# A change to a kernel

A Trainium2 kernel in Tile for eight cores. Each change is traced through the code before it is run; then its result is given, and at the end why.

## The inputs

From the reference program:

~~~python
D_MODEL = 1024
BATCH = 1
SEQ = 1024
DEPTH = 1
N_META = 16
D_MIX = D_MODEL
D_SC = D_MIX // 2
D_CF = D_MIX - D_SC
N_GROUPS_SC = 8
N_GROUPS_CF = 8
SC_WIDTH = 3
CF_WIDTH = 31
D_IN = 3 * D_SC + 2 * D_CF
PEER_HEADS = 8
PEER_N_KEYS = 128
PEER_N_EXPERTS = PEER_N_KEYS * PEER_N_KEYS
PEER_D_KEY = 256
PEER_D_HALF = PEER_D_KEY // 2
PEER_TOPK = 16
PEER_CHUNK = 256
EPS = 1e-6
kernel_name = "hymba_conv_peer_block"
_drawn_inputs = setup_float32
def setup_float32(seed: int = 0) -> dict:
    key = jax.random.key(0)
    ks = jax.random.split(key, 20)
    f32 = jnp.float32
    nrm = lambda k, shape, s: (jax.random.normal(k, shape, f32) * s)
    gain = lambda k, shape: 1.0 + 0.02 * jax.random.normal(k, shape, f32)
    return {
        "x": nrm(ks[0], (BATCH, SEQ, D_MODEL), 1.0),
        "meta_tokens": nrm(ks[1], (N_META, D_MODEL), 1.0),
        "norm_mix_g": gain(ks[2], (DEPTH, D_MODEL)),
        "w_in": nrm(ks[3], (DEPTH, D_MODEL, D_IN), D_MODEL ** -0.5),
        "sc_conv_w": nrm(ks[4], (DEPTH, SC_WIDTH, D_SC), SC_WIDTH ** -0.5),
        "cf_conv_w": nrm(ks[5], (DEPTH, CF_WIDTH, D_CF), CF_WIDTH ** -0.5),
        "cf_conv_b": nrm(ks[6], (DEPTH, D_CF), 0.02),
        "cf_ln_g": gain(ks[7], (DEPTH, D_CF)),
        "cf_ln_b": nrm(ks[8], (DEPTH, D_CF), 0.02),
        "out_norm_g_sc": gain(ks[9], (DEPTH, D_SC)),
        "out_norm_g_cf": gain(ks[10], (DEPTH, D_CF)),
        "w_out": nrm(ks[11], (DEPTH, D_MIX, D_MODEL), D_MIX ** -0.5),
        "norm_ffn_g": gain(ks[12], (DEPTH, D_MODEL)),
        "peer_w_q": nrm(ks[13], (DEPTH, D_MODEL, PEER_HEADS * PEER_D_KEY), D_MODEL ** -0.5),
        "peer_sub_keys": nrm(ks[14], (DEPTH, PEER_HEADS, 2, PEER_N_KEYS, PEER_D_HALF), PEER_D_HALF ** -0.5),
        "peer_u": nrm(ks[15], (DEPTH, PEER_N_EXPERTS, D_MODEL), D_MODEL ** -0.5),
        "peer_v": nrm(ks[16], (DEPTH, PEER_N_EXPERTS, D_MODEL), PEER_HEADS ** -0.5),
        "final_norm_g": gain(ks[17], (D_MODEL,)),
    }
def setup_float32(seed=0):
    import zlib
    import numpy as np
    out = dict(_drawn_inputs(seed))
    spreads = {}
    factors = {'cf_ln_g': 8.695,
     'cf_ln_b': 9.595,
     'out_norm_g_sc': 10.845,
     'out_norm_g_cf': 9.925,
     'norm_ffn_g': 10.172,
     'final_norm_g': 8.335}
    for name, (base, spread) in spreads.items():
        noise = np.random.default_rng([zlib.crc32(name.encode()), seed]).standard_normal(out[name].shape)
        drawn = base * np.exp(spread * noise) if base else spread * noise
        out[name] = __import__('jax').numpy.asarray(drawn.astype(out[name].dtype))
    for name, factor in factors.items():
        out[name] = (out[name] * factor).astype(out[name].dtype)
    return out
def setup_inputs():
    return {k: jnp.asarray(v).astype(jnp.bfloat16) for k, v in setup_float32(0).items()}
~~~

## The kernel

This version passes the check below.

~~~python
from concourse import mybir
import concourse.bass as bass
from concourse.masks import make_identity
from concourse.kernels.custom_comms import mesh
BF = mybir.dt.bfloat16
F32 = mybir.dt.float32
U32 = mybir.dt.uint32
Alu = mybir.AluOpType
Act = mybir.ActivationFunctionType
AX = mybir.AxisListType
CORES = ("core_a", "core_b", "hbm")
G8 = [list(range(8))]
KB = 1024
EPS = 1e-6
NCH = 4
TC = 32
NDG, NDV, NPE = 14, 23, 27
NCAND = 112
def input_shard_spec():
    return {"peer_u": (None, CORES, None), "peer_v": (None, CORES, None)}
def kernel(tc, ins, outs):
    nc = tc.nc
    out = outs[0]
    pid = nc.sync.partition_id()
    order = {mybir.EngineType.PE, mybir.EngineType.Activation, mybir.EngineType.DVE, mybir.EngineType.SP,
             mybir.EngineType.Pool}
    with (
        tc.manual_schedule(engines=order),
        tc.sbuf_pool(name="small", bufs=1) as sm,
        tc.sbuf_pool(name="big", bufs=1) as big,
        tc.psum_pool(name="psum", bufs=1) as pp,
    ):
        def S(shape, dt, name, bufs=1):
            return sm.tile(shape, dt, name=name, bufs=bufs)
        def B(shape, dt, name, kb):
            return big.tile(shape, dt, name=name, offset=int(kb * KB))
        def MM(name="mm"):
            return pp.tile([128, 512], F32, name=name, tag="mm", bufs=4)
        def TP(name="tp"):
            return pp.tile([128, 8, 128], BF, name=name, tag="tp", bufs=2)
        def CV(name="cv"):
            return pp.tile([128, 512], F32, name=name, tag="cv", bufs=2)
        xo = S([128, 1024], BF, "xo")
        nc.sync.dma_start(out=xo[:], in_=ins["x"][0, bass.ds(pid * 128, 128), :])
        warm = B([128, 512], BF, "warm", 106)
        nc.vector.memset(warm[:], 0.0)
        ha = B([32, 1024], BF, "ha", 122)
        hb = B([32, 1024], BF, "hb", 124)
        nc.vector.memset(ha[:], 0.0)
        nc.vector.memset(hb[:], 0.0)
        nc.sync.dma_start(out=ha[:], in_=ins["x"][0, bass.ds((pid * 128 + 992) % 1024, 32), :],
                          cond=pid > 0, bounds_check="skip_entire_dma")
        nc.sync.dma_start(out=hb[16:32, :], in_=ins["meta_tokens"][:, :],
                          cond=pid < 1, bounds_check="skip_entire_dma")
        vec1 = B([8, 128], BF, "vec1", 126)
        nc.scalar.dma_start(out=vec1[:], in_=ins["norm_mix_g"][0].rearrange("(a b) -> a b", b=128))
        cfw = B([124, 128], BF, "cfw", 126.5)
        nc.scalar.dma_start(out=cfw[:], in_=ins["cf_conv_w"][0].rearrange("k (a b) -> (k a) b", b=128))
        scw = B([12, 128], BF, "scw", 127)
        nc.scalar.dma_start(out=scw[:], in_=ins["sc_conv_w"][0].rearrange("k (a b) -> (k a) b", b=128))
        g4 = B([4, 256], BF, "g4", 129)
        nc.scalar.dma_start(out=g4[:], in_=ins["final_norm_g"][:].rearrange("(q f) -> q f", q=4))
        vec2 = B([20, 128], BF, "vec2", 126.25)
        Win = {}
        for i, g0 in enumerate((2048, 1536, 1024, 0, 512)):
            Win[g0] = B([128, 8, 512], BF, f"Win{i}", 8 * i)
            nc.sync.dma_start(out=Win[g0][:], in_=ins["w_in"][0, :, g0:g0 + 512].rearrange("(k p) c -> p k c", p=128))
            if i == 1:
                lng = B([128, 512], BF, "lng", 130)
                lnb = B([128, 512], BF, "lnb", 131)
                nc.sync.dma_start(out=lng[:], in_=ins["cf_ln_g"][0:1, :].broadcast_to([128, 512]))
                nc.sync.dma_start(out=lnb[:], in_=ins["cf_ln_b"][0:1, :].broadcast_to([128, 512]))
                nc.sync.dma_start(out=vec2[16:20, :], in_=ins["cf_conv_b"][0].rearrange("(a b) -> a b", b=128))
                nc.sync.dma_start(out=vec2[0:4, :], in_=ins["out_norm_g_sc"][0].rearrange("(a b) -> a b", b=128))
                nc.sync.dma_start(out=vec2[4:8, :], in_=ins["out_norm_g_cf"][0].rearrange("(a b) -> a b", b=128))
                nc.sync.dma_start(out=vec2[8:16, :], in_=ins["norm_ffn_g"][0].rearrange("(a b) -> a b", b=128))
        Wout = B([128, 8, 1024], BF, "Wout", 74)
        nc.sync.dma_start(out=Wout[:, 4:8], in_=ins["w_out"][0, 512:1024, :].rearrange("(k p) c -> p k c", p=128))
        nc.sync.dma_start(out=Wout[:, 0:4], in_=ins["w_out"][0, 0:512, :].rearrange("(k p) c -> p k c", p=128))
        un = []
        for blk in range(16):
            un.append(B([128, 1024], BF, f"un{blk}", 2 * blk))
            nc.sync.dma_start(out=un[blk][:], in_=ins["peer_u"][0, blk * 128:(blk + 1) * 128, :])
        ident = S([128, 128], BF, "ident")
        make_identity(nc, ident[:])
        mhalf = S([128, 1], F32, "mhalf")
        nc.gpsimd.memset(mhalf[:], -0.5)
        eps1 = S([128, 1], F32, "eps1")
        nc.gpsimd.memset(eps1[:], EPS)
        eps4 = S([128, 1], F32, "eps4")
        nc.gpsimd.memset(eps4[:], 4 * EPS)
        io16 = S([128, 16, 16], BF, "io16")
        nc.gpsimd.iota(io16[:], pattern=[[1, 16], [0, 16]], base=0, channel_multiplier=0, allow_small_or_imprecise_dtypes=True)
        ioE = S([128, 128, 16], BF, "ioE")
        nc.gpsimd.iota(ioE[:], pattern=[[1, 128], [0, 16]], base=0, channel_multiplier=0, allow_small_or_imprecise_dtypes=True)
        def rstd_of(ms, p0, p1, name, eps):
            t = S([128, 1], F32, name + "m")
            r = S([128, 1], F32, name + "r")
            nc.gpsimd.tensor_tensor(out=t[p0:p1, :], in0=ms, in1=eps[p0:p1, :], op=Alu.add)
            nc.gpsimd.tensor_tensor(out=r[p0:p1, :], in0=t[p0:p1, :], in1=mhalf[p0:p1, :], op=Alu.pow)
            return r
        E4 = B([4, 32, 4], BF, "E4", 128.5)
        nc.vector.tensor_copy(out=E4[:], in_=ident[0:4, 0:4].unsqueeze(1).broadcast_to([4, 32, 4]))
        E32 = B([32, 32, 4], BF, "E32", 128.75)
        nc.vector.tensor_copy(out=E32[:], in_=ident[0:32, 0:32].unsqueeze(2).broadcast_to([32, 32, 4]))
        vT = S([128, 28], F32, "vT")
        wT = S([128, 136], F32, "wT")
        def busy(n):
            pw = MM("pw")
            for _ in range(n):
                nc.tensor.matmul(pw[:], lhsT=warm[:, 0:128], rhs=warm[:], start=True, stop=True)
        busy(4)
        t0 = TP()
        nc.tensor.transpose(t0[:, 0, 0:8], vec1[:], ident[0:8, 0:8])
        nc.tensor.transpose(t0[:, 1, 0:124], cfw[:], ident[0:124, 0:124])
        nc.tensor.transpose(t0[:, 2, 0:12], scw[:], ident[0:12, 0:12])
        nc.vector.tensor_copy(out=vT[:, 0:8], in_=t0[:, 0, 0:8])
        junk = B([128, 1024], F32, "junk", 146)
        ssx = S([128, 1], F32, "ssx")
        nc.scalar.activation(out=junk[:], in_=xo[:], func=Act.Square, scale=1.0 / 32, accum_out=ssx[:])
        halo = B([32, 1024], BF, "halo", 132)
        nc.vector.tensor_tensor(out=halo[:], in0=ha[:], in1=hb[:], op=Alu.add)
        ssh = S([128, 1], F32, "ssh")
        junk2 = B([32, 1024], F32, "junk2", 142)
        nc.vector.scalar_tensor_tensor(out=junk2[:], in0=halo[:], scalar=1.0 / 1024, in1=halo[:], op0=Alu.mult, op1=Alu.mult,
                                       accum_out=ssh[0:32, :])
        same = S([128, 128], F32, "same")
        psm = CV("psm")
        nc.tensor.matmul(psm[:, 0:128], lhsT=E32[:].rearrange("p a b -> p (a b)"), rhs=E32[:].rearrange("p a b -> p (a b)"), start=True, stop=True)
        nc.scalar.copy(out=same[:], in_=psm[:, 0:128])
        gq = S([128, 256], BF, "gq")
        pgq = CV("pgq")
        nc.tensor.matmul(pgq[:, 0:256], lhsT=E4[:].rearrange("p a b -> p (a b)"), rhs=g4[:], start=True, stop=True)
        nc.scalar.copy(out=gq[:], in_=pgq[:, 0:256])
        busy(5)
        rx = rstd_of(ssx[:], 0, 128, "rx", eps1)
        nc.scalar.mul(out=wT[:, 0:124], in_=t0[:, 1, 0:124], mul=0.5)
        nc.scalar.copy(out=wT[:, 124:136], in_=t0[:, 2, 0:12])
        xn = B([128, 1024], BF, "xn", 134)
        hn = B([32, 1024], BF, "hn", 136)
        for a in range(2):
            nc.vector.tensor_scalar(out=xn[:, a * 512:(a + 1) * 512], in0=xo[:, a * 512:(a + 1) * 512], scalar1=rx[:], scalar2=None, op0=Alu.mult)
        rh = rstd_of(ssh[0:32, :], 0, 32, "rh", eps1)
        nc.scalar.mul(out=hn[:], in_=halo[:], mul=rh[0:32, :])
        hnT = B([128, 8, 160], BF, "hnT", 138)
        t1 = [TP("t1"), pp.tile([128, 8, 128], BF, name="t1", tag="cv", bufs=2)]
        gmix = vT[:, 0:8].unsqueeze(2)
        for a in range(2):
            for k in range(4):
                nc.tensor.transpose(t1[a][:, k, :], xn[:, (4 * a + k) * 128:(4 * a + k + 1) * 128], ident[:])
            nc.vector.tensor_tensor(out=hnT[:, 4 * a:4 * a + 4, 32:160], in0=t1[a][:, 0:4], in1=gmix[:, 4 * a:4 * a + 4].broadcast_to([128, 4, 128]), op=Alu.mult)
        busy(1)
        t2 = TP("t2")
        for k in range(8):
            nc.tensor.transpose(t2[:, k, 0:32], hn[:, k * 128:(k + 1) * 128], ident[0:32, 0:32])
        nc.vector.tensor_tensor(out=hnT[:, :, 0:32], in0=t2[:, :, 0:32], in1=gmix.broadcast_to([128, 8, 32]), op=Alu.mult)
        busy(1)
        diag = B([128, 4 * NPE + 12, 128], BF, "diag", 40)
        dcf = diag[:, 0:4 * NPE, :].rearrange("p (j c) n -> p j c n", c=4)
        wcf = wT[:, 0:124].rearrange("p (j c) -> p j c", c=4)
        def pool_taps(o, w, n):
            nc.gpsimd.affine_select(out=o, in_=w.unsqueeze(2).broadcast_to([128, n, 128]), pattern=[[0, n], [1, 128]],
                                    compare_op=Alu.is_equal, fill=0.0, base=0, channel_multiplier=-1)
        for ct in range(4):
            pool_taps(dcf[:, 0:NDG, ct, :], wcf[:, 0:NDG, ct], NDG)
        pool_taps(diag[:, 4 * NPE:, :], wT[:, 124:136], 12)
        def dve_taps(ct):
            for j in range(NDG, NDV):
                nc.vector.tensor_scalar(out=dcf[:, j, ct, :], in0=ident[:], scalar1=wcf[:, j, ct:ct + 1], scalar2=None, op0=Alu.mult)
        def act_taps(ct):
            for j in range(NDV, NPE):
                nc.scalar.mul(out=dcf[:, j, ct, :], in_=ident[:], mul=wcf[:, j, ct:ct + 1])
        def proj(col, cts, t0=0):
            n = 160 - t0
            ps = MM("pj")
            for i, ct in enumerate(cts):
                for k in range(8):
                    nc.tensor.matmul(ps[:, i * n:(i + 1) * n], lhsT=Win[col][:, k, ct * 128: ct * 128 + 128],
                                     rhs=hnT[:, k, t0:], start=k == 0, stop=k == 7)
            return ps
        UT = [B([128, 4, 8, 128], BF, f"UT{g}", 90 + 8 * g) for g in range(4)]
        def load_T(blk, eng, bank="tp", later=False):
            t7 = pp.tile([128, 8, 128], BF, name="t7", tag=bank, bufs={"tp": 2, "mm": 4, "cv": 2}[bank])
            for k in range(8):
                nc.tensor.transpose(t7[:, k, :], un[blk][:, k * 128:(k + 1) * 128], ident[:])
            def evac():
                (nc.scalar.copy if eng == "a" else nc.vector.tensor_copy)(out=UT[blk // 4][:, blk % 4], in_=t7[:])
            if later:
                return evac
            evac()
        ucf = B([128, 4, 160], BF, "ucf", 141)
        usc = B([128, 4, 130], BF, "usc", 143)
        pg, th = [], []
        act_taps(0)
        for half in range(2):
            pg.append(proj(2048, (2 * half, 2 * half + 1)))
            th.append(B([128, 320], F32, f"th{half}", 146 + 2 * half))
            nc.scalar.activation(out=th[half][:], in_=pg[half][:, 0:320], func=Act.Tanh, scale=0.5)
            act_taps(1 + half)
        act_taps(3)
        t0b = TP()
        nc.tensor.transpose(t0b[:, 0, 0:20], vec2[:], ident[0:20, 0:20])
        nc.scalar.copy(out=vT[:, 8:28], in_=t0b[:, 0, 0:20])
        pa = [proj(1536, (2 * half, 2 * half + 1)) for half in range(2)]
        def gate_cf(half):
            nc.vector.scalar_tensor_tensor(out=ucf[:, 2 * half:2 * half + 2, :].rearrange("p a b -> p (a b)"), in0=th[half][:],
                                           scalar=1.0, in1=pa[half][:, 0:320], op0=Alu.add, op1=Alu.mult)
        dve_taps(0)
        dve_taps(1)
        gate_cf(0)
        dve_taps(2)
        acc = B([128, 4, 128], F32, "acc", 122)
        accb = B([128, 4, 128], BF, "accb", 124)
        gate_cf(1)
        dve_taps(3)
        for j in range(NPE, 31):
            for ct in range(4):
                src = ucf[:, ct, 2 + j:130 + j]
                if j == NPE:
                    nc.vector.tensor_scalar(out=acc[:, ct, :], in0=src, scalar1=wcf[:, j, ct:ct + 1], scalar2=vT[:, 24 + ct:25 + ct],
                                            op0=Alu.mult, op1=Alu.add)
                else:
                    o = accb if j == 30 else acc
                    nc.vector.scalar_tensor_tensor(out=o[:, ct, :], in0=src, scalar=wcf[:, j, ct:ct + 1], in1=acc[:, ct, :],
                                                   op0=Alu.mult, op1=Alu.add)
        pcf = CV("pcf")
        for ct in range(4):
            for j in range(NPE):
                nc.tensor.matmul(pcf[:, ct * 128:(ct + 1) * 128], lhsT=ucf[:, ct, 2 + j:130 + j], rhs=diag[:, j * 4 + ct, :],
                                 start=ct + j == 0, stop=False)
        for ct in range(4):
            nc.tensor.matmul(pcf[:, ct * 128:(ct + 1) * 128], lhsT=accb[:, ct, :], rhs=ident[:], start=False, stop=ct == 3)
        bst = S([128, 6], F32, "bst")
        bag = S([128, 2], F32, "bag")
        nc.vector.bn_stats(out=bst[:], in_=pcf[:])
        nc.vector.bn_aggr(out=bag[:], in_=bst[:])
        rln = rstd_of(bag[:, 1:2], 0, 128, "rln", eps1)
        z = B([128, 512], F32, "z", 162)
        nc.vector.tensor_scalar(out=z[:], in0=pcf[:], scalar1=bag[:, 0:1], scalar2=rln[:], op0=Alu.subtract, op1=Alu.mult)
        nc.vector.tensor_tensor(out=z[:], in0=z[:], in1=lng[:], op=Alu.mult)
        nc.vector.tensor_tensor(out=z[:], in0=z[:], in1=lnb[:], op=Alu.add)
        cgs = []
        for half in range(2):
            cts = (2 * half, 2 * half + 1)
            pc = proj(1024, cts, 30)
            cgs.append(B([128, 260], F32, f"cgs{half}", 150 + 2 * half))
            nc.scalar.copy(out=cgs[half][:], in_=pc[:, 0:260])
            px = proj(0, cts, 30)
            if half == 0:
                tz = B([128, 512], F32, "tz", 164)
                nc.scalar.activation(out=tz[:], in_=z[:], func=Act.Tanh, scale=0.5)
            nc.vector.tensor_tensor(out=usc[:, 2 * half:2 * half + 2, :].rearrange("p a b -> p (a b)"), in0=cgs[half][:],
                                    in1=px[:, 0:260], op=Alu.mult)
            if half == 0:
                nc.vector.scalar_tensor_tensor(out=z[:], in0=tz[:], scalar=1.0, in1=z[:], op0=Alu.add, op1=Alu.mult)
                scf = S([128, 1], F32, "scf")
        yn = B([128, 1024], BF, "yn", 160)
        nc.scalar.activation(out=tz[:], in_=z[:], func=Act.Square, scale=512.0 ** -0.5, accum_out=scf[:])
        rcf = rstd_of(scf[:], 0, 128, "rcf", eps4)
        nc.vector.tensor_scalar(out=yn[:, 512:1024], in0=z[:], scalar1=rcf[:], scalar2=None, op0=Alu.mult)
        pbg = MM("pbg")
        for k in range(8):
            nc.tensor.matmul(pbg[:], lhsT=hnT[:, k, 32:160], rhs=Win[512][:, k, :], start=k == 0, stop=k == 7)
        bgs = B([128, 512], F32, "bgs", 156)
        nc.scalar.copy(out=bgs[:], in_=pbg[:])
        psc = CV("psc")
        for ct in range(4):
            for j in range(3):
                nc.tensor.matmul(psc[:, ct * 128:(ct + 1) * 128], lhsT=usc[:, ct, j:128 + j],
                                 rhs=diag[:, (NPE + j) * 4 + ct, :], start=j == 0, stop=j == 2)
        ysc = B([128, 512], F32, "ysc", 158)
        nc.vector.tensor_tensor(out=ysc[:], in0=bgs[:], in1=psc[:], op=Alu.mult)
        ssc = S([128, 1], F32, "ssc")
        nc.scalar.activation(out=bgs[:], in_=ysc[:], func=Act.Square, scale=512.0 ** -0.5, accum_out=ssc[:])
        yT = B([128, 8, 128], BF, "yT", 166)
        def y_T(hf):
            t3 = TP()
            for k in range(4):
                nc.tensor.transpose(t3[:, k, :], yn[:, (4 * hf + k) * 128:(4 * hf + k + 1) * 128], ident[:])
            nc.vector.tensor_tensor(out=yT[:, 4 * hf:4 * hf + 4, :], in0=t3[:, 0:4, :],
                                    in1=vT[:, 8 + 4 * hf:12 + 4 * hf].unsqueeze(2).broadcast_to([128, 4, 128]), op=Alu.mult)
        load_T(0, "a", "mm")
        y_T(1)
        load_T(1, "a", "mm")
        rsc = rstd_of(ssc[:], 0, 128, "rsc", eps1)
        nc.vector.tensor_scalar(out=yn[:, 0:512], in0=ysc[:], scalar1=rsc[:], scalar2=None, op0=Alu.mult)
        h = S([128, 1024], F32, "h")
        ph = [MM("ph0"), MM("ph1")]
        for k in range(4, 8):
            for hf in range(2):
                nc.tensor.matmul(ph[hf][:], lhsT=yT[:, k, :], rhs=Wout[:, k, hf * 512:(hf + 1) * 512], start=k == 4, stop=False)
        y_T(0)
        load_T(2, "v", "cv")
        ss2 = S([128, 2], F32, "ss2")
        junk3 = B([128, 1024], F32, "junk3", 146)
        for hf in range(2):
            for k in range(4):
                nc.tensor.matmul(ph[hf][:], lhsT=yT[:, k, :], rhs=Wout[:, k, hf * 512:(hf + 1) * 512], start=False, stop=k == 3)
            nc.vector.tensor_tensor(out=h[:, hf * 512:(hf + 1) * 512], in0=xo[:, hf * 512:(hf + 1) * 512], in1=ph[hf][:], op=Alu.add)
            nc.scalar.activation(out=junk3[:, hf * 512:(hf + 1) * 512], in_=h[:, hf * 512:(hf + 1) * 512], func=Act.Square,
                                 scale=1.0 / 32, accum_out=ss2[:, hf:hf + 1])
        ss2s = S([128, 1], F32, "ss2s")
        nc.vector.tensor_scalar(out=ss2s[:], in0=ss2[:, 0:1], scalar1=EPS, scalar2=None, op0=Alu.add)
        r2 = rstd_of(ss2[:, 1:2], 0, 128, "r2", ss2s)
        h2 = B([128, 1024], BF, "h2", 168)
        load_T(3, "a", "cv")
        load_T(4, "v", "tp")
        nc.scalar.mul(out=h2[:, 512:1024], in_=h[:, 512:1024], mul=r2[:])
        nc.vector.tensor_scalar(out=h2[:, 0:512], in0=h[:, 0:512], scalar1=r2[:], scalar2=None, op0=Alu.mult)
        ev = [load_T(5, "a", "mm", True), load_T(6, "v", "mm", True)]
        h2T = S([128, 2, 8, 64], BF, "h2T")
        t4 = TP()
        for k in range(8):
            nc.tensor.transpose(t4[:, k, :], h2[:, k * 128:(k + 1) * 128], ident[:])
        for a in range(2):
            nc.vector.tensor_tensor(out=h2T[:, a], in0=t4[:, :, 64 * a:64 * a + 64], in1=vT[:, 16:24].unsqueeze(2).broadcast_to([128, 8, 64]), op=Alu.mult)
        for e in ev:
            e()
        Wq = [None] * 4
        Wq[0] = B([128, 8, 512], BF, "Wq0", 0)
        nc.sync.dma_start(out=Wq[0][:], in_=ins["peer_w_q"][0, :, 0:512].rearrange("(k p) c -> p k c", p=128))
        hall = [B([128, 8, 8, 64], BF, f"hall{a}", 40 + 8 * a) for a in range(2)]
        with tc.collective(replica_groups=G8, shared_outs=[hall[0][:], hall[1][:]], sems=2) as cc:
            for a in range(2):
                cc.remote_dma_broadcast_einops(hall[a][:].rearrange("p r k t -> p r (k t)"), h2T[:, a].rearrange("p k t -> p (k t)"),
                                               remote_sem=cc.sems[a], repeat="R p f -> S p R f")
            for a in range(2):
                cc.wait_inc(cc.sems[a], 16, acquire=[hall[a][:]])
        token = S([1, 1], F32, "token")
        gate = nc.gpsimd.memset(token[:], 0.0)
        V = [None] * 4
        knat = B([128, 16, 128], BF, "knat", 122)
        d = nc.sync.dma_start(out=knat[:], in_=ins["peer_sub_keys"][0].rearrange("h s n d -> n (h s) d"))
        tc.add_manual_dep(d.ins, gate.ins.name, mybir.DependencyInfo(mybir.DependencyClass.Sync, mybir.DependencyReason.DATA))
        def load_Wq(g):
            Wq[g] = B([128, 8, 512], BF, f"Wq{g}", 8 * g)
            return nc.sync.dma_start(out=Wq[g][:], in_=ins["peer_w_q"][0, :, g * 512:(g + 1) * 512].rearrange("(k p) c -> p k c", p=128))
        def load_V(g):
            V[g] = B([128, 4, 1024], BF, f"V{g}", 122 + 8 * g)
            nc.sync.dma_start(out=V[g][:], in_=ins["peer_v"][0, g * 512:(g + 1) * 512, :].rearrange("(b p) d -> p b d", p=128))
        gfin = S([128, 1024], BF, "gfin")
        for blk in range(7, 16):
            load_T(blk, "av"[blk % 2], ("tp", "cv", "mm")[blk % 3])
        for g in range(1, 4):
            load_Wq(g)
        for g in range(1, 4):
            load_V(g)
        nc.sync.dma_start(out=gfin[:], in_=ins["final_norm_g"][:].unsqueeze(0).broadcast_to([128, 1024]))
        acts = [B([128, 8, 8, 128], BF, "act0", 56), B([128, 8, 8, 128], BF, "act1", 154)]
        def up(blk, hf):
            pu = MM("pu")
            for k in range(8):
                nc.tensor.matmul(pu[:], lhsT=UT[blk // 4][:, blk % 4, k, :], rhs=hall[hf][:, :, k, :],
                                 start=k == 0, stop=k == 7)
            nc.scalar.activation(out=acts[blk // 8][:, blk % 8, :, 64 * hf:64 * hf + 64], in_=pu[:].rearrange("p (a b) -> p a b", b=64),
                                 func=Act.Gelu_apprx_tanh)
        s = B([128, 16, 128], F32, "s", 32)
        v = S([128, 8, 2, 16], F32, "v")
        idx = S([128, 8, 2, 16], U32, "idx")
        nxt = [(0, 0), (1, 0), (2, 0), (0, 1), (1, 1), (2, 1)] + [(b, hf) for b in range(3, 16) for hf in range(2)]
        for g in range(4):
            pq = MM("pq")
            for i in range(4):
                for k in range(8):
                    nc.tensor.matmul(pq[:, i * 128:(i + 1) * 128], lhsT=Wq[g][:, k, i * 128:(i + 1) * 128], rhs=h2T[:, :, k, :],
                                     start=k == 0, stop=k == 7)
            qT = S([128, 4, 128], BF, "qT", bufs=2)
            nc.scalar.copy(out=qT[:].rearrange("p a b -> p (a b)"), in_=pq[:])
            up(*nxt.pop(0))
            if g == 0:
                up(*nxt.pop(0))
                keysT = B([128, 16, 128], BF, "keysT", 126)
                for g_ in range(2):
                    t5 = TP()
                    for f in range(8):
                        nc.tensor.transpose(t5[:, f, :], knat[:, g_ * 8 + f, :], ident[:])
                    nc.scalar.copy(out=keysT[:, g_ * 8:g_ * 8 + 8, :], in_=t5[:])
                up(*nxt.pop(0))
            pS = CV("pS")
            for i in range(4):
                nc.tensor.matmul(pS[:, i * 128:(i + 1) * 128], lhsT=qT[:, i, :], rhs=keysT[:, g * 4 + i, :], start=True, stop=True)
            nc.scalar.copy(out=s[:, g * 4:g * 4 + 4, :].rearrange("p a b -> p (a b)"), in_=pS[:])
            for i in range(4):
                f = g * 4 + i
                hh, sd = f // 2, f % 2
                sr = S([128, 128], F32, "sr", bufs=2)
                nc.vector.max(out=v[:, hh, sd, 0:8], in_=s[:, f, :])
                nc.vector.match_replace(out=sr[:], in_to_replace=v[:, hh, sd, 0:8], in_values=s[:, f, :], imm_value=-3.0e38)
                nc.vector.max(out=v[:, hh, sd, 8:16], in_=sr[:])
                nc.vector.max_index(out=idx[:, hh, sd, 0:8], in_max=v[:, hh, sd, 0:8], in_values=s[:, f, :])
                nc.vector.max_index(out=idx[:, hh, sd, 8:16], in_max=v[:, hh, sd, 8:16], in_values=sr[:])
        load_V(0)
        hd = nc.dram_tensor("h_last", [64, 1024], F32)
        nc.sync.dma_start(out=hd[:, :], in_=h[64:128, :])
        hq = {}
        for c in (2, 3):
            hq[c] = B([128, 256], F32, f"hq{c}", 70 + c)
            nc.sync.dma_start(out=hq[c][:], in_=hd[32 * c - 64:32 * c - 32, :].rearrange("t (q f) -> (t q) f", q=4))
        for _ in range(8):
            up(*nxt.pop(0))
        cand = B([128, 8, NCAND], F32, "cand", 0)
        nc.vector.tensor_tensor(out=cand[:, :, 0:64].rearrange("p h (i j) -> p h i j", j=16),
                                in0=v[:, :, 0, 0:4].unsqueeze(3).broadcast_to([128, 8, 4, 16]),
                                in1=v[:, :, 1, :].unsqueeze(2).broadcast_to([128, 8, 4, 16]), op=Alu.add)
        nc.vector.tensor_tensor(out=cand[:, :, 64:112].rearrange("p h (i j) -> p h i j", j=4),
                                in0=v[:, :, 0, 4:16].unsqueeze(3).broadcast_to([128, 8, 12, 4]),
                                in1=v[:, :, 1, 0:4].unsqueeze(2).broadcast_to([128, 8, 12, 4]), op=Alu.add)
        vals = S([128, 8, 16], F32, "vals")
        pos = S([128, 8, 16], U32, "pos")
        for hh in range(8):
            cr = S([128, NCAND], F32, "cr", bufs=2)
            nc.vector.max(out=vals[:, hh, 0:8], in_=cand[:, hh, :])
            nc.vector.match_replace(out=cr[:], in_to_replace=vals[:, hh, 0:8], in_values=cand[:, hh, :], imm_value=-3.0e38)
            nc.vector.max(out=vals[:, hh, 8:16], in_=cr[:])
            nc.vector.max_index(out=pos[:, hh, 0:8], in_max=vals[:, hh, 0:8], in_values=cand[:, hh, :])
            nc.vector.max_index(out=pos[:, hh, 8:16], in_max=vals[:, hh, 8:16], in_values=cr[:])
        ex = S([128, 8, 16], F32, "ex")
        nc.vector.tensor_tensor(out=ex[:], in0=vals[:], in1=vals[:, :, 0:1].broadcast_to([128, 8, 16]), op=Alu.subtract)
        nc.scalar.activation(out=ex[:], in_=ex[:], func=Act.Exp)
        zs = S([128, 8], F32, "zs")
        nc.vector.tensor_reduce(out=zs[:], in_=ex[:], axis=AX.X, op=Alu.add)
        nc.vector.reciprocal(out=zs[:], in_=zs[:])
        gat = S([128, 3, 128], BF, "gat")
        nc.vector.tensor_tensor(out=gat[:, 2, :].rearrange("p (a b) -> p a b", b=16), in0=ex[:],
                                in1=zs[:].unsqueeze(2).broadcast_to([128, 8, 16]), op=Alu.mult)
        posf = pos[:].rearrange("p a b -> p (a b)")
        ri = B([128, 4, 128], U32, "ri", 12)
        rf = B([128, 4, 128], F32, "rf", 14)
        ge = S([128, 128], F32, "ge")
        nc.vector.tensor_scalar(out=ri[:, 0, :], in0=posf, scalar1=4, scalar2=None, op0=Alu.logical_shift_right)
        nc.vector.tensor_scalar(out=ri[:, 1, :], in0=posf, scalar1=15, scalar2=None, op0=Alu.bitwise_and)
        nc.vector.tensor_scalar(out=ri[:, 2, :], in0=posf, scalar1=2, scalar2=None, op0=Alu.logical_shift_right)
        nc.vector.tensor_scalar(out=ri[:, 3, :], in0=posf, scalar1=3, scalar2=None, op0=Alu.bitwise_and)
        nc.vector.tensor_scalar(out=ge[:], in0=posf, scalar1=64.0, scalar2=None, op0=Alu.is_ge)
        nc.vector.tensor_copy(out=rf[:], in_=ri[:])
        nc.vector.scalar_tensor_tensor(out=rf[:, 2, :], in0=rf[:, 2, :], scalar=-12.0, in1=rf[:, 0, :], op0=Alu.add, op1=Alu.subtract)
        nc.vector.tensor_tensor(out=rf[:, 3, :], in0=rf[:, 3, :], in1=rf[:, 1, :], op=Alu.subtract)
        nc.vector.tensor_tensor(out=rf[:, 2:4, :], in0=rf[:, 2:4, :], in1=ge[:].unsqueeze(1).broadcast_to([128, 2, 128]), op=Alu.mult)
        rk = S([128, 2, 128], BF, "rk")
        nc.vector.tensor_tensor(out=rk[:], in0=rf[:, 0:2, :], in1=rf[:, 2:4, :], op=Alu.add)
        idf = S([128, 8, 2, 16], BF, "idf")
        nc.vector.tensor_copy(out=idf[:], in_=idx[:])
        for sd in range(2):
            m1 = B([128, 8, 16, 16], BF, f"m1_{sd}", 4 + 4 * sd)
            nc.vector.tensor_tensor(out=m1[:], in0=io16[:].unsqueeze(1).broadcast_to([128, 8, 16, 16]),
                                    in1=rk[:, sd, :].rearrange("p (h k) -> p h k", k=16).unsqueeze(2).broadcast_to([128, 8, 16, 16]),
                                    op=Alu.is_equal)
            nc.vector.tensor_tensor(out=m1[:], in0=m1[:], in1=idf[:, :, sd, :].unsqueeze(3).broadcast_to([128, 8, 16, 16]), op=Alu.mult)
            n = 8
            while n > 1:
                nc.vector.tensor_tensor(out=m1[:, :, 0:n, :], in0=m1[:, :, 0:n, :], in1=m1[:, :, n:2 * n, :], op=Alu.add)
                n //= 2
            nc.vector.tensor_tensor(out=gat[:, sd, :].rearrange("p (h k) -> p h k", k=16), in0=m1[:, :, 0, :], in1=m1[:, :, 1, :], op=Alu.add)
        while len(nxt) > 10:
            up(*nxt.pop(0))
        gT = S([128, 3, 128], BF, "gT")
        t6 = TP()
        for i in range(3):
            nc.tensor.transpose(t6[:, i, :], gat[:, i, :], ident[:])
        nc.vector.tensor_copy(out=gT[:], in_=t6[:, 0:3, :])
        up(*nxt.pop(0))
        recvs = []
        offs = [74, 82, 32, 0]
        for c in range(NCH):
            send = B([128, 8, 16, TC], BF, f"send{c}", 16 + 8 * (c % 2))
            for q in range(2):
                up(*nxt.pop(0))
                if (c, q) == (0, 1):
                    up(*nxt.pop(0))
                tk = c * TC + q * 16
                Bm = B([128, 128, 16], BF, f"Bm{c}{q}", 0 + 4 * q)
                Am = B([128, 128, 16], BF, f"Am{c}{q}", 8 + 4 * q)
                nc.vector.tensor_tensor(out=Bm[:], in0=ioE[:], in1=gT[:, 1, tk:tk + 16].unsqueeze(1).broadcast_to([128, 128, 16]), op=Alu.is_equal)
                nc.vector.tensor_tensor(out=Am[:], in0=ioE[:], in1=gT[:, 0, tk:tk + 16].unsqueeze(1).broadcast_to([128, 128, 16]), op=Alu.is_equal)
                nc.vector.tensor_tensor(out=Am[:], in0=Am[:], in1=gT[:, 2, tk:tk + 16].unsqueeze(1).broadcast_to([128, 128, 16]), op=Alu.mult)
                for t in range(0, 16, 4):
                    pG = (CV, MM)[(t // 4) % 2]("pG")
                    for u in range(4):
                        nc.tensor.matmul(pG[:, u * 128:(u + 1) * 128], lhsT=Bm[:, :, t + u], rhs=Am[:, :, t + u], start=True, stop=True)
                    tt = q * 16 + t
                    nc.scalar.copy(out=send[:, :, :, tt:tt + 4].rearrange("p s e t -> p t (s e)"),
                                   in_=pG[:].rearrange("p (t e) -> p t e", t=4))
            recv = B([128, 8, 16, TC], BF, f"recv{c}", offs[c])
            mesh.tile_mesh_alltoall_device(tc, recv[:].rearrange("p s e t -> p s (e t)"), send[:].rearrange("p s e t -> p s (e t)"),
                                           replica_groups=G8)
            recvs.append(recv)
        og = B([128, 8, 1024], BF, "og", 40)
        Hs, s2s, r2s = {}, {}, {}
        last = NCH - 1
        orows = out[0].rearrange("(r t) d -> t r d", t=128)
        def mix(c):
            Hs[c] = B([128, 16, 2, 128], BF, f"H{c}", 90 + 8 * (c % 2))
            for u in range(2):
                for b in range(0, 16, 8):
                    t_ = c * TC + u * 16
                    nc.vector.tensor_tensor(out=Hs[c][:, b:b + 8, u, :].rearrange("p e (r t) -> p e r t", t=16),
                                            in0=acts[b // 8][:, :, :, t_:t_ + 16],
                                            in1=recvs[c][:, :, b:b + 8, u * 16:u * 16 + 16].rearrange("p r e t -> p e r t"), op=Alu.mult)
        def down(c, u, hooks={}):
            if u == 0:
                s2s[c] = B([128, 2, 1024], BF, f"s2_{c}", 16 + 4 * (c % 2))
            po = [MM("po0"), MM("po1")]
            for b in range(16):
                if b in hooks:
                    hooks[b]()
                for hf in range(2):
                    nc.tensor.matmul(po[hf][:], lhsT=Hs[c][:, b, u, :], rhs=V[b // 4][:, b % 4, hf * 512:(hf + 1) * 512],
                                     start=b == 0, stop=b == 15)
            nc.scalar.copy(out=s2s[c][:, u, 0:512], in_=po[0][:])
            (nc.vector.tensor_copy if c == last else nc.scalar.copy)(out=s2s[c][:, u, 512:1024], in_=po[1][:])
        def alltoall(o, i, pattern):
            mesh.tile_mesh_alltoall_device(tc, o, i, pattern, {"i": 16}, replica_groups=G8)
        def reduce_rows(c):
            r2s[c] = B([128, 8, 1024], BF, f"r2_{c}", 106)
            for u in range(2):
                q = c * TC + 16 * u
                alltoall(r2s[c][q:q + 16], s2s[c][:, u, :], "R (S i) f -> S i R f")
        def norm_rows(c, hfin, parts):
            p0, p1 = c * TC, (c + 1) * TC
            sst = S([128, 1], F32, f"sst{c}")
            nc.vector.tensor_scalar(out=sst[p0:p1, :], in0=parts[p0:p1, 0:1], scalar1=EPS, scalar2=None, op0=Alu.add)
            rf_ = rstd_of(parts[p0:p1, 1:2], p0, p1, f"rfin{c}", sst)
            fo = B([128, 1024], BF, f"fo{c}", 176)
            nc.vector.scalar_tensor_tensor(out=fo[p0:p1, :], in0=hfin[p0:p1, :], scalar=rf_[p0:p1, :], in1=gfin[p0:p1, :],
                                           op0=Alu.mult, op1=Alu.mult)
            def gather():
                mesh.tile_mesh_allgather_device(tc, og[p0:p1], fo[p0:p1, :], "R p f -> S p R f", replica_groups=G8)
                nc.sync.dma_start(out=orows[p0:p1], in_=og[p0:p1])
            return gather
        def final_tiles(c):
            return (S([128, 2], F32, f"ssf{c}"), B([128, 1024], F32, f"hfin{c}", 170), B([128, 512], F32, f"jk{c}", 174))
        def finish_rows(c):
            p0, p1 = c * TC, (c + 1) * TC
            ssf, hfin, jk = final_tiles(c)
            for hf in range(2):
                cs = slice(hf * 512, (hf + 1) * 512)
                nc.vector.tensor_reduce(out=hfin[p0:p1, cs], in_=r2s[c][p0:p1, :, cs].rearrange("p r f -> p f r"), axis=AX.X, op=Alu.add)
                nc.vector.tensor_tensor(out=hfin[p0:p1, cs], in0=hfin[p0:p1, cs], in1=h[p0:p1, cs], op=Alu.add)
                nc.scalar.activation(out=jk[p0:p1, :], in_=hfin[p0:p1, cs], func=Act.Square, scale=1.0 / 32,
                                     accum_out=ssf[p0:p1, hf:hf + 1])
            return norm_rows(c, hfin, ssf)
        quarters = out[0].rearrange("(r t) (q f) -> (t q) r f", t=128, q=4)
        class Part:
            def __init__(self, c, us):
                self.c, self.us = c, us
                self.p = slice(64 * us[0], 64 * us[-1] + 64)
                self.n = f"{c}{us[0]}"
            def tile(self, cols, dt, name, kb):
                return B([128, cols], dt, name + self.n, kb)
            def reduce(self):
                self.r2 = B([128, 8, 256], BF, "r2q" + self.n, 24 + 4 * (self.c % 2))
                for u in self.us:
                    mesh.tile_mesh_alltoall_device(tc, self.r2[64 * u:64 * u + 64], s2s[self.c][:, u, :], "R (S i) (q f) -> S (i q) R f",
                                                   {"i": 16, "q": 4}, replica_groups=G8)
            def reduce_stack(self):
                self.r2 = self.tile(1024, BF, "r2s", 12)
                mesh.tile_mesh_alltoall_device(tc, self.r2[:], s2s[self.c][:, self.us[0], :], "R (S i) f -> S (R i) f", {"i": 16}, replica_groups=G8)
            def squares(self):
                self.ss = S([128, 1], F32, "pss" + self.n)
                jk = self.tile(256, F32, "pjk", 10)
                nc.scalar.activation(out=jk[self.p], in_=self.hf[self.p], func=Act.Square, scale=1.0 / 32, accum_out=self.ss[self.p])
            def add(self):
                self.hf = self.tile(256, F32, "phf", 6 + self.c)
                nc.vector.tensor_reduce(out=self.hf[self.p], in_=self.r2[self.p].rearrange("p r f -> p f r"), axis=AX.X, op=Alu.add)
                nc.vector.tensor_tensor(out=self.hf[self.p], in0=self.hf[self.p], in1=hq[self.c][self.p], op=Alu.add)
                self.squares()
            def add_stack(self):
                self.hf = self.tile(256, F32, "phf", 14)
                pr = pp.tile([128, 256], F32, name="pr", tag="tp", bufs=2)
                for q in range(4):
                    nc.tensor.matmul(pr[self.p], lhsT=selq[:, q, :], rhs=self.r2[:, q * 256:(q + 1) * 256], start=q == 0, stop=q == 3)
                nc.vector.tensor_tensor(out=self.hf[self.p], in0=hq[self.c][self.p], in1=pr[self.p], op=Alu.add)
                self.squares()
            def norm(self):
                pt = pp.tile([128, 1], F32, name="pt", tag="cv", bufs=2)
                nc.tensor.matmul(pt[self.p], lhsT=same[self.p, self.p], rhs=self.ss[self.p], start=True, stop=True)
                self.ms = S([128, 1], F32, "pms" + self.n)
                nc.vector.tensor_copy(out=self.ms[self.p], in_=pt[self.p])
                r = rstd_of(self.ms[self.p], self.p.start, self.p.stop, "pr" + self.n, eps1)
                self.fo = self.tile(256, BF, "pfo", 11 + 0.5 * self.us[0])
                nc.vector.scalar_tensor_tensor(out=self.fo[self.p], in0=self.hf[self.p], scalar=r[self.p, :], in1=gq[self.p], op0=Alu.mult, op1=Alu.mult)
            def gather(self):
                og2 = B([128, 8, 256], BF, "og2" + self.n, 90 + 4 * self.us[0] if self.c == last else 114)
                mesh.tile_mesh_allgather_device(tc, og2[self.p], self.fo[self.p], "R p f -> S p R f", replica_groups=G8)
                q0 = self.c * TC * 4
                nc.sync.dma_start(out=quarters[q0 + self.p.start:q0 + self.p.stop], in_=og2[self.p])
        mix(0)
        mix(1)
        down(0, 0)
        down(0, 1)
        reduce_rows(0)
        mix(2)
        sel = S([128, 16], BF, "sel")
        nc.vector.tensor_copy(out=sel[:], in_=ident[:, 0:16])
        for r in range(1, 8):
            nc.vector.tensor_tensor(out=sel[:], in0=sel[:], in1=ident[:, r * 16:r * 16 + 16], op=Alu.add)
        selq = S([128, 4, 64], BF, "selq")
        nc.vector.memset(selq[:], 0.0)
        for q in range(4):
            nc.vector.tensor_copy(out=selq[:, q, :].rearrange("p (m q) -> p m q", q=4)[:, :, q], in_=sel[:])
        down(1, 0)
        gather = finish_rows(0)
        down(1, 1)
        reduce_rows(1)
        gather()
        mix(3)
        down(2, 0)
        gather = finish_rows(1)
        down(2, 1)
        two = Part(2, (0, 1))
        two.reduce()
        gather()
        parts = [Part(3, (0,)), Part(3, (1,))]
        two_add = {9: two.add, 14: two.norm}
        down(3, 0, two_add)
        parts[0].reduce()
        two.gather()
        down(3, 1, {9: parts[0].add, 14: parts[0].norm})
        parts[1].reduce_stack()
        parts[0].gather()
        parts[1].add_stack()
        parts[1].norm()
        parts[1].gather()
~~~

## The check

Each version is built for the chip and then run in the instruction-level simulator with its race detector on. The run must end, and the outputs must be finite and agree with the reference within bounds. A version can fail by a data race, a semaphore race, a deadlock, NaN or inf, wrong values, a read of memory that it has not written, or a refusal by the build. The simulator fills memory that was never written with NaN and refuses most reads of bytes that still belong to an earlier tile. Tile gives a tile its slot at its first write; tiles of one tag take their slots in the order in which the code first writes them, while other ready work may be reordered; a deadlock over slots is found when the kernel is built.

## Change 1, to the kernel above

~~~diff
--- before.py
+++ after.py
@@ -52,6 +52,11 @@
                           cond=pid > 0, bounds_check="skip_entire_dma")
         nc.sync.dma_start(out=hb[16:32, :], in_=ins["meta_tokens"][:, :],
                           cond=pid < 1, bounds_check="skip_entire_dma")
+        un = []
+        def load_U(blk):
+            un.append(B([128, 1024], BF, f"un{blk}", 108 if blk == 0 else 2 * blk if blk < 12 else 146 + 2 * blk))
+            (nc.scalar if blk == 0 else nc.sync).dma_start(out=un[blk][:], in_=ins["peer_u"][0, blk * 128:(blk + 1) * 128, :])
+        load_U(0)
         vec1 = B([8, 128], BF, "vec1", 126)
         nc.scalar.dma_start(out=vec1[:], in_=ins["norm_mix_g"][0].rearrange("(a b) -> a b", b=128))
         cfw = B([124, 128], BF, "cfw", 126.5)
@@ -77,10 +82,10 @@
         Wout = B([128, 8, 1024], BF, "Wout", 74)
         nc.sync.dma_start(out=Wout[:, 4:8], in_=ins["w_out"][0, 512:1024, :].rearrange("(k p) c -> p k c", p=128))
         nc.sync.dma_start(out=Wout[:, 0:4], in_=ins["w_out"][0, 0:512, :].rearrange("(k p) c -> p k c", p=128))
-        un = []
-        for blk in range(16):
-            un.append(B([128, 1024], BF, f"un{blk}", 2 * blk))
-            nc.sync.dma_start(out=un[blk][:], in_=ins["peer_u"][0, blk * 128:(blk + 1) * 128, :])
+        for blk in range(1, 12):
+            load_U(blk)
+        knat = B([128, 16, 128], BF, "knat", 122)
+        nc.sync.dma_start(out=knat[:], in_=ins["peer_sub_keys"][0].rearrange("h s n d -> (h s n) d").rearrange("(p j) d -> p j d", j=16))
         ident = S([128, 128], BF, "ident")
         make_identity(nc, ident[:])
         mhalf = S([128, 1], F32, "mhalf")
@@ -329,9 +334,6 @@
         token = S([1, 1], F32, "token")
         gate = nc.gpsimd.memset(token[:], 0.0)
         V = [None] * 4
-        knat = B([128, 16, 128], BF, "knat", 122)
-        d = nc.sync.dma_start(out=knat[:], in_=ins["peer_sub_keys"][0].rearrange("h s n d -> n (h s) d"))
-        tc.add_manual_dep(d.ins, gate.ins.name, mybir.DependencyInfo(mybir.DependencyClass.Sync, mybir.DependencyReason.DATA))
         def load_Wq(g):
             Wq[g] = B([128, 8, 512], BF, f"Wq{g}", 8 * g)
             return nc.sync.dma_start(out=Wq[g][:], in_=ins["peer_w_q"][0, :, g * 512:(g + 1) * 512].rearrange("(k p) c -> p k c", p=128))
@@ -339,10 +341,20 @@
             V[g] = B([128, 4, 1024], BF, f"V{g}", 122 + 8 * g)
             nc.sync.dma_start(out=V[g][:], in_=ins["peer_v"][0, g * 512:(g + 1) * 512, :].rearrange("(b p) d -> p b d", p=128))
         gfin = S([128, 1024], BF, "gfin")
-        for blk in range(7, 16):
+        for blk in range(7, 12):
             load_T(blk, "av"[blk % 2], ("tp", "cv", "mm")[blk % 3])
-        for g in range(1, 4):
-            load_Wq(g)
+        keysT = B([128, 128, 16], BF, "keysT", 126)
+        for g in range(2):
+            t5 = TP()
+            for j in range(8):
+                nc.tensor.transpose(t5[:, j, :], knat[:, g * 8 + j, :], ident[:])
+            (nc.scalar.copy if g == 0 else nc.vector.tensor_copy)(out=keysT[:, :, g * 8:g * 8 + 8].rearrange("d p j -> d j p"), in_=t5[:])
+        d = load_Wq(1)
+        tc.add_manual_dep(d.ins, gate.ins.name, mybir.DependencyInfo(mybir.DependencyClass.Sync, mybir.DependencyReason.DATA))
+        load_Wq(2)
+        load_Wq(3)
+        for blk in range(12, 16):
+            load_U(blk)
         for g in range(1, 4):
             load_V(g)
         nc.sync.dma_start(out=gfin[:], in_=ins["final_norm_g"][:].unsqueeze(0).broadcast_to([128, 1024]))
@@ -366,20 +378,17 @@
                                      start=k == 0, stop=k == 7)
             qT = S([128, 4, 128], BF, "qT", bufs=2)
             nc.scalar.copy(out=qT[:].rearrange("p a b -> p (a b)"), in_=pq[:])
-            up(*nxt.pop(0))
-            if g == 0:
-                up(*nxt.pop(0))
-                keysT = B([128, 16, 128], BF, "keysT", 126)
-                for g_ in range(2):
-                    t5 = TP()
-                    for f in range(8):
-                        nc.tensor.transpose(t5[:, f, :], knat[:, g_ * 8 + f, :], ident[:])
-                    nc.scalar.copy(out=keysT[:, g_ * 8:g_ * 8 + 8, :], in_=t5[:])
+            if g > 0:
                 up(*nxt.pop(0))
             pS = CV("pS")
             for i in range(4):
-                nc.tensor.matmul(pS[:, i * 128:(i + 1) * 128], lhsT=qT[:, i, :], rhs=keysT[:, g * 4 + i, :], start=True, stop=True)
+                f = g * 4 + i
+                nc.tensor.matmul(pS[:, i * 128:(i + 1) * 128], lhsT=qT[:, i, :], rhs=keysT[:, f * 8:f * 8 + 8, :].rearrange("d p j -> d (p j)"),
+                                 start=True, stop=True)
             nc.scalar.copy(out=s[:, g * 4:g * 4 + 4, :].rearrange("p a b -> p (a b)"), in_=pS[:])
+            if g == 0:
+                for _ in range(3):
+                    up(*nxt.pop(0))
             for i in range(4):
                 f = g * 4 + i
                 hh, sd = f // 2, f % 2
@@ -390,6 +399,8 @@
                 nc.vector.max_index(out=idx[:, hh, sd, 0:8], in_max=v[:, hh, sd, 0:8], in_values=s[:, f, :])
                 nc.vector.max_index(out=idx[:, hh, sd, 8:16], in_max=v[:, hh, sd, 8:16], in_values=sr[:])
         load_V(0)
+        for blk in range(12, 16):
+            load_T(blk, "a", ("tp", "cv", "mm")[blk % 3])
         hd = nc.dram_tensor("h_last", [64, 1024], F32)
         nc.sync.dma_start(out=hd[:, :], in_=h[64:128, :])
         hq = {}
~~~

### Trace

1. The hunks, in order.
 - `load_U` is defined and called for block 0. `un0` goes to 108 KB on the ACT queue. Blocks 1..11 are placed at `2 * blk` and blocks 12..15 at `146 + 2 * blk`.
 - The 16-block loop becomes `range(1, 12)`. `knat` at 122 KB is loaded here with row order `(p j) d`.
 - The old gated `knat` load is removed.
 - The loop before the score phase now transposes only blocks 7..11. `keysT` becomes `[128, 128, 16]`, evacuated by ACT and DVE. The manual edge moves to `load_Wq(1)`, and blocks 12..15 are loaded after `load_Wq(3)`.
 - The score loop moves `up` calls and reads `keysT` through a new slice.
 - `load_T(12..15)` follows `load_V(0)`.

2. Do the new `un` addresses collide? A block is 1024 × 2 = 2 KB. `un0` holds 108..110. `warm` holds 106..107, so they are disjoint. UT2 holds 106..114 and is first written by `load_T(8)`; the only reader of `un0` is `load_T(0)`, far earlier on PE. The release of `un0` therefore does not depend on UT2.

3. Blocks 1..11 hold 2..24 KB, on top of `Win[2048]` (0..8), `Win[1536]` (8..16) and `Win[1024]` (16..24). Their DMAs stand in the code before the `proj` reads, so each must wait for a release. `un1` needs both `proj(2048)` halves, `un4` needs `proj(1536)`, and `un8` to `un11` need `proj(1024)`. None of those projections reads `un`, so no cycle forms. `load_T(1)` comes after `proj(1024)` on PE.

4. Is `knat` at 122..126 a deadlock? `acc` (122..124) and `accb` (124..125) appear later in the code than the `knat` DMA, while the readers of `knat` come later still. If `knat` took the bytes first, `acc` would wait on `t5`, which PE reaches only after the `accb` matmuls: a cycle. What decides it is who writes first.
 - On the SP queue `knat` stands behind `un8..un11`, which need `Win[1024]` released.
 - `Win[1024]` is read by `pc = proj(1024, cts, 30)`, in PE order after `lhsT=accb[:, ct, :]`. Those matmuls need `accb` complete.
 - All engines are in `order`, so queues keep code order. `acc` and `accb` thus have their slots, and the last read of `accb` is issued, before SP can reach `knat`.
 
 `ha` and `hb`, the earlier holders, end at the `halo` add. The cycle cannot form. The wait of `knat` on the release of `accb` orders the bytes.

5. Blocks 12..15 hold 170..178. `h2` ends at 170, and `act1` at 154 + 16 = 170. `hfin` (170..174), `jk` (174..176) and `fo` (176..178) are first written in `finish_rows(0)`, after `load_T(12..15)`. The top of the big pool was already 178 by `fo`, so no space grows.

6. Does the key layout stay right? A flat row is f·128 + n, with p = row // 16 and j = row % 16, hence p = 8f + n // 16 and j = n % 16.
 - The transpose of `knat[:, g * 8 + j, :]` yields [d, p] in `t5[:, j, :]`.
 - The evacuation view `"d p j -> d j p"` of `keysT[:, :, g*8:g*8+8]` puts it at `keysT[d, p, 8g + j]`.
 - For f = 0 the slice takes p 0..7, giving n = 16·p + j over 0..127. For f = 7 it is p 56..63. For f = 15 it is p 120..127.
 
 Flattening `(p j)` gives a contiguous 128 columns in order n. The column meaning equals the old `keysT[:, f, :]`. In DRAM, `(h s n)` merges because those dimensions are contiguous, and each partition reads 16·128·2 = 4096 bytes.

7. Are the operands legal? Transposes write bf16 into a 2 KB bank in runs of 128, an even count. The Trainium skill's PSUM page allows ScalarE and VectorE reads of any dtype at element alignment. The output is SBUF with element step 16 on p, a plain free-dimension stride. ACT writes j 0..7 and DVE writes j 8..15: disjoint 16-byte pieces, and Tile derives the waits of the `pS` matmuls on both.

8. `keysT` at 126..130 covers `vec1`, `vec2`, `cfw`, `scw`, `E4`, `E32` and `g4`. The last reader among them is the `t0b` transpose of `vec2`, long before. `load_V(0)` at 122..130 overlays `knat` and `keysT`. Its DMA stands after the g = 3 `pS` matmuls in code, and its release wait names those readers. SP blocking there holds up only `hd` and later loads, which the `pS` matmuls do not need.

9. Who lost a wait with the moved edge? Formerly the `knat` load was tied to `gate`, now `load_Wq(1)` is. The `t5` transposes use `knat`, ungated, and do not need the collective. `Wq1` at 8..16 overlays `un4..un7`, read by `load_T(4..7)`. `Wq2` at 16..24 overlays `un8..un11`, read by `load_T(8..11)`, issued earlier on PE. `Wq3` at 24..32 overlays `Win[0]`, read by `proj(0)`. `gate` follows the collective, which needs `h2T`; SP work ahead of it, up to `Wq0`, needs `load_T(1..3)`. No loop arises.

10. PSUM tags and PE order. `load_T(7..11)` uses cv, mm, tp, cv, mm; `t5` uses tp twice. At g = 0 the order is pq, qT copy, pS, s copy, then three `up`. Every bank has its evacuation on ACT or DVE later in the same order. `load_T(12..15)` uses tp, cv, mm, tp, all evacuated by ACT, waiting on DMAs that SP issues behind `Wq3` only; those need nothing from PE after the g loop.

11. `up` counts: 3 + 1 + 1 + 1 = 6 in the loop, as 4 + 2 before. The next eight reach blocks 3..6, then `while len(nxt) > 10` takes 18 down to 10, blocks 7..10. Block 12 is first used in the chunk loop, after `load_T(12)`. No `UT` block is read before its write. `un` is appended in order 0, 1..11, 12..15, so `un[blk]` matches. The `g` reused in the `t5` loop is reset by later loops.

12. Weighing: no fault was found on any printed line. The riskiest access is the early `knat` DMA over `acc`/`accb`, closed by the SP order behind `un11` and the PE order of `accb` before `proj(1024)`. Remaining doubt lies in how the builder treats that overlay, which would show as a deadlock. The forecast is a pass.

Verdict before the run: it passes the check (chance of passing: 86 in 100).

### Result

The version deadlocked.

~~~text
concourse.bass_interp.DeadlockException: Deadlock detected!
Tile un8_163 (needed by I-164, InstDMACopy from kernel.py::58) is waiting for a slot of tag 'offset=16384 bytes=2048 bufs=1 align_bytes=32' of pool 'big' (bufs=1); live tiles on the bytes of that tag's free slots: Win2_140.
If tiles on the same bytes must be live at the same time, give one of them other bytes, for example with offset= or a larger ring window.
Core 0, ins I-166, InstDMACopy from kernel.py::58 deadlocked waiting for instruction I-164, InstDMACopy from kernel.py::58 to start in instruction I-166
Core 0, ins I-168, InstDMACopy from kernel.py::58 deadlocked waiting for instruction I-166, InstDMACopy from kernel.py::58 to start in instruction I-168
Core 0, ins I-172, InstDMACopy from kernel.py::88 deadlocked waiting for instruction I-170, InstDMACopy from kernel.py::58 to start in instruction I-172
Core 0, ins I-411, InstTensorScalarPtr from kernel.py::225 deadlocked waiting for instruction I-172, InstDMACopy from kernel.py::88 to start in instruction I-411
Core 0, ins I-412, InstTensorScalarPtr from kernel.py::225 deadlocked waiting for instruction I-411, InstTensorScalarPtr from kernel.py::225 to start in instruction I-412
Core 0, ins I-413, InstTensorScalarPtr from kernel.py::225 deadlocked waiting for instruction I-412, InstTensorScalarPtr from kernel.py::225 to start in instruction I-413
Core 0, ins I-415, InstTensorScalarPtr from kernel.py::229 deadlocked waiting for instruction I-411, InstTensorScalarPtr from kernel.py::225 to complete in instruction I-415
Core 0, ins I-415, InstTensorScalarPtr from kernel.py::229 deadlocked waiting for instruc
~~~

## Trying a fix

The message says that `un8` (I-164) waits for `Win2`, and I-166, I-168 and I-172 wait behind it in queue order. I-172 is the `knat` load. I-411 is the first write of `acc`, and it waits for I-172. The message is cut after I-415. Tile keeps first writes on overlapping bytes in program order: the moved `knat` DMA precedes `acc` at 122, so `acc` needs the last `t5` transpose first. But `knat` stands behind `un8` to `un11`, which need `proj(1024)`, and PE reaches that only after the `accb` matmuls. Step 4 described such a cycle but let arrival time decide. The early load needs bytes with no tile first written between it and `t5`. At 114..118 the only successor before the score phase ends is `UT3`, first written by `load_T(12)`. The early ungated load stays.

~~~diff
--- before.py
+++ after.py
@@ -85,5 +85,5 @@
         for blk in range(1, 12):
             load_U(blk)
-        knat = B([128, 16, 128], BF, "knat", 122)
+        knat = B([128, 16, 128], BF, "knat", 114)
         nc.sync.dma_start(out=knat[:], in_=ins["peer_sub_keys"][0].rearrange("h s n d -> (h s n) d").rearrange("(p j) d -> p j d", j=16))
         ident = S([128, 128], BF, "ident")
~~~

`acc` and `accb` now follow only `ha` and `hb`, so PE reaches `proj(1024)` and SP passes `un8`. `knat` takes 114..118, above `UT2` and `warm`; `UT3` and the later `r2_` and `og2` tiles are first written after `t5`. The space total is unchanged. `V0` still waits for `keysT`. The remaining risk is a second fault hidden by the deadlock, in the collective's surroundings or the new key layout; the counts and index arithmetic hold, so a pass is likely. Chance of passing: 88 in 100.

The patched version passed the check.

The run confirms that the ring was the only fault the check found: with `knat` at 114..118 the version passes (it was not run on a chip). The patch cures the fault and gives up nothing of the change, since `UT3` is first written by `load_T(12)`, which follows `t5` on PE anyway. Placing `acc` and `accb` at 118..121 instead should also serve, though it was not run: bytes 122..126 would then have no tile first written between the load and `t5` either. The try states that condition as a need, which is stricter than the rule. A tile first written there does no harm as long as neither the load nor `t5` waits for it, directly or through a queue.

## Why change 1 failed

The deciding rule is that overlapping tiles in `big` take their bytes in the code's order of first writes, even when their tags differ; each waits for the last use of the earlier ones. It comes from Tile's placement of tiles by offset, and arrival in time plays no part.

In the passing kernel the `knat` DMA came after `acc` and `accb` in the code, so `knat` waited for them and nothing that PE needed before `proj(1024)` waited for the `knat` load.

The build stops while ordering instructions, so no program exists.

The trace in hindsight. Step 4 went wrong. It named a ring over these bytes, then dismissed it with "What decides it is who writes first" and "`acc` and `accb` thus have their slots". It took arrival in time as the rule and reasoned from the end state: SP cannot reach `knat` until `accb` has been read. The rule given with the check, that tiles of one tag are first written in code order, pointed the other way; on these bytes code order decides between different tags too.

The printed code showed the order: the `knat` DMA directly follows `for blk in range(1, 12):`, far above `acc = B([128, 4, 128], F32, "acc", 122)`. With `acc` behind `knat`, the facts that step 4 listed close the ring, and the patched version opens it by taking the shared bytes away. Issuing `knat` ahead of `un8` would not have been enough: `acc` would still wait for `t5`, which stands on PE behind the `accb` matmuls.

Step 3's "so no cycle forms" looked at whether the projections read `un`, not at what PE must finish before `proj(1024)` or at what queues behind `un11`. Step 12 repeated the false closure, though it did name this overlay as the riskiest access. The key layout of step 6 and the `up` counts of step 11 hold.

To carry over. When a load is hoisted, list every tile on its bytes whose first write now follows it in the code, and make that tile wait for the load and its last reader. Then follow the load's queue, and the queue of its last reader, back through each wait to see whether anything ahead of them depends on that tile.
